# A change to a kernel

A Trainium2 kernel in Tile for eight cores. Each change is traced through the code before it is run; then its result is given, and at the end why.

## The inputs

From the reference program:

~~~python
D_MODEL = 1024
BATCH = 1
SEQ = 4096
DEPTH = 1
HEAD_DIM = 64
ATTN_WIDTH = D_MODEL // 2
N_ATTN_HEADS = ATTN_WIDTH // HEAD_DIM
SG_WIDTH = D_MODEL // 2
SG_GROUP_DIM = 64
N_SG_GROUPS = SG_WIDTH // SG_GROUP_DIM
SG_CHUNK = 128
MEM_WIDTH = D_MODEL // 2
N_MEM_HEADS = 4
MEM_HEAD_DIM = MEM_WIDTH // N_MEM_HEADS
N_MEM = 256
D_MIX = ATTN_WIDTH + SG_WIDTH + MEM_WIDTH
IN_WIDTHS = (ATTN_WIDTH, ATTN_WIDTH, ATTN_WIDTH, ATTN_WIDTH,
             2 * SG_WIDTH, SG_WIDTH,
             MEM_WIDTH, MEM_WIDTH)
IN_WIDTH = sum(IN_WIDTHS)
DILATED_CONFIGS = ((128, 1), (512, 4), (2048, 16))
BAND_BLOCK = 64
N_REL_BUCKETS = 32
REL_MAX_DISTANCE = 1024
EPS = 1e-6
NEG_BIG = -1e30
kernel_name = "hybrid_dilated_sgu_memory_layer"
_first_inputs = setup_float32
_narrow_inputs = setup_float32
~~~

The reference program's inputs, by name, type and shape, before any split over the cores:

~~~text
x: bfloat16 [1, 4096, 1024]
mem: bfloat16 [1, 256, 1024]
norm_g: bfloat16 [1, 1024]
mem_norm_g: bfloat16 [1, 1024]
w_in: bfloat16 [1, 1024, 4608]
sg_ln_g: bfloat16 [1, 512]
sg_ln_b: bfloat16 [1, 512]
sg_w: bfloat16 [1, 8, 128, 128]
sg_b: bfloat16 [1, 8, 128]
w_mem_kv: bfloat16 [1, 1024, 1024]
w_out: bfloat16 [1, 1536, 1024]
rel_bias: bfloat16 [32, 8]
final_norm_g: bfloat16 [1024]
~~~

## The kernel

This version passes the check below. Lines that stand in the diff are not repeated here, as marked.

~~~python
# ... lines 1 to 4 stand in the diff
F32 = mybir.dt.float32
BF = mybir.dt.bfloat16
ACT = mybir.ActivationFunctionType
ALU = mybir.AluOpType
AX = mybir.AxisListType
BIG = 1.0e30
GROUPS = [list(range(8))]
CFG = ((1, 1, 32), (4, 4, 8), (16, 16, 2))
def input_shard_spec():
    all8 = ("core_a", "core_b", "hbm")
    return {"rel_bias": (None, all8), "w_mem_kv": (None, None, all8)}
def _bucket(rel):
    half, max_exact = 16, 8
    ret = (rel > 0).astype(np.int32) * half
    n = np.abs(rel)
    large = max_exact + (np.log(np.maximum(n, 1).astype(np.float32) / max_exact)
                         / math.log(1024 / max_exact) * (half - max_exact)).astype(np.int32)
    large = np.minimum(large, half - 1)
    return (ret + np.where(n < max_exact, n, large)).astype(np.int32)
def _onehot():
    oh = np.zeros((32, 3 * 129), np.float32)
    rel = np.arange(129) - 64
    for c, (d, _, _) in enumerate(CFG):
        b = _bucket(rel * d)
        oh[b, c * 129 + np.arange(129)] = 1.0
# ... lines 30 to 90 stand in the diff
            r = wk.tile([128, n], F32, name=name + "r")
            nc.gpsimd.tensor_tensor(r[:], v[:], mhalf[:, 0:n], ALU.pow)
            return r
        hT = cst.tile([128, 8, 512], BF, name="hT")
        for t in range(4):
            junk = w1.tile([128, 1024], BF, name="junk")
            ssq = wk.tile([128, 1], F32, name="ssq")
            nc.scalar.activation(junk[:], xt[t][:], ACT.Square, accum_out=ssq[:])
            r = rstd_of(ssq[:], 1, 1.0 / 1024, "xr")
            xs = wk.tile([128, 1024], BF, name="xs")
            nc.vector.tensor_scalar(xs[:], xt[t][:], r[:], None, ALU.mult)
            tp = pt.tile([128, 8, 128], BF, name="pt")
            for k in range(8):
# ... lines 104 to 152 stand in the diff
        acc = pj.tile([128, 512], F32, name="pj")
        nc.tensor.matmul(acc[:, 0:387], rbB[:], oh[:], start=True, stop=True)
        vt = w1.tile([128, 3, 384], F32, name="fo")
        nc.gpsimd.memset(vt[:], BIG)
        nc.vector.tensor_copy(vt[:, :, 0:129], acc[:, 0:387].rearrange("p (c t) -> p c t", c=3))
        vtd = dr.tile([128 * 1152], F32, name="vtd")
        nc.gpsimd.dma_start(out=vtd[:].rearrange("(p f) -> p f", p=128), in_=vt[:].rearrange("p c t -> p (c t)"))
        Bt = cst.tile([128, 3, 256], F32, name="Bt")
        for c in range(3):
# ... lines 162 to 191 stand in the diff
                for ii in range(2):
                    i = 2 * h + ii
                    r, n = tiles[i]
                    lo, hi = kind[i]
                    q0 = r + d * 128 * n
                    k0 = r + d * (128 * n - 64 + lo)
                    nk = hi - lo
# ... lines 199 to 204 stand in the diff
                lo, hi = kind[i]
                nc.tensor.transpose(T[:, i, 0, :], p[:, i, 0:128], ident[:])
                nc.tensor.transpose(T[0:hi - 128, i, 1, :], p[:, i, 128:hi], ident[:])
            if all(k[1] == 192 for k in kind):
                nc.vector.tensor_copy(pT[:, :, 0, :], T[:, :, 0, :])
                nc.vector.tensor_copy(pT[0:64, :, 1, :], T[0:64, :, 1, :])
            elif any(k[1] == 192 for k in kind):
                nc.vector.tensor_copy(pT[:, 0:3], T[:, 0:3])
                nc.vector.tensor_copy(pT[:, 3, 0, :], T[:, 3, 0, :])
# ... lines 214 to 229 stand in the diff
            else:
# ... lines 231 to 242 stand in the diff
            nc.vector.tensor_tensor(f[:], M[:].unsqueeze(2).to_broadcast([128, 8, 3]), tv, ALU.subtract)
            nc.scalar.activation(f[:], f[:], ACT.Exp)
            fl = wk.tile([128, 8, 3], F32, name="fl")
            nc.vector.tensor_tensor(fl[:], f[:], lv, ALU.mult)
# ... lines 247 to 402 stand in the diff
                for i, k in enumerate((4, 5, 6, 7, 8, 9, 10, 11, 0, 1, 2, 3)):
                    nc.tensor.matmul(acc[:], yT[:, k, :], wo[k // 4][:, k % 4, 512 * n:512 * n + 512], start=(i == 0), stop=(i == 11))
                nc.vector.tensor_tensor(z[:, 512 * n:512 * n + 512], acc[:], xt[t][:, 512 * n:512 * n + 512], ALU.add)
            junk = w1.tile([128, 1024], BF, name="junk")
# ... lines 407 to 415 stand in the diff
            nc.sync.dma_start(out=out[0, 1024 * t:1024 * t + 1024, :].rearrange("(r p) c -> p r c", p=128), in_=og[:])
~~~

## The check

Each version is built for the chip and then run in the instruction-level simulator with its race detector on. The run must end, and the outputs must be finite and agree with the reference within bounds. A version can fail by a data race, a semaphore race, a deadlock, NaN or inf, wrong values, a read of memory that it has not written, or a refusal by the build. The simulator fills memory that was never written with NaN and refuses most reads of bytes that still belong to an earlier tile. Tile gives a tile its slot at its first write; tiles of one tag take their slots in the order in which the code first writes them, while other ready work may be reordered; a deadlock over slots is found when the kernel is built. The race detector takes semaphore waits and drains, with what follows from them, as order. Queue order serves between TensorE's matmuls and transposes, except in the row-tile case below; on another engine it does not order a compute instruction's write after an earlier compute instruction's read, whatever the distance. It also counts as data races, when nothing orders them, two engines on one PSUM bank and 32-partition quadrant, reads included; two matmuls from different row tiles of one tiling mode into one bank and quadrant; and two Pool instructions in which different Q7 cores both read or both write the same 16 partitions, the cores being counted from each operand's start partition. A wait on an engine's compute instruction covers its earlier compute instructions. Most reads of SBUF or PSUM bytes last written under another tensor's name are refused, padding included.

## Change 1, to the kernel above

~~~diff
--- before.py
+++ after.py
@@ -1,4 +1,5 @@
 import math
+from contextlib import ExitStack
 import numpy as np
 import concourse.bass as bass
 from concourse import mybir
@@ -30,61 +31,43 @@
     return oh
 def kernel(tc, ins, outs):
     nc = tc.nc
-    x, mem = ins["x"], ins["mem"]
+    x, mem, w_in = ins["x"], ins["mem"], ins["w_in"]
     out = outs[0]
-    from contextlib import ExitStack
     with ExitStack() as st:
         E = st.enter_context
         cst = E(tc.tile_pool(name="cst", bufs=1))
+        big = E(tc.tile_pool(name="big", bufs=2))
         wp = E(tc.tile_pool(name="wp", bufs=4))
         wk = E(tc.tile_pool(name="wk", bufs=2))
         w1 = E(tc.tile_pool(name="w1", bufs=1))
-        wk3 = E(tc.tile_pool(name="wk3", bufs=2))
+        wk3 = E(tc.tile_pool(name="wk3", bufs=3))
         pj = E(tc.tile_pool(name="pj", bufs=2, space=bass.MemoryType.PSUM))
-        ps = E(tc.tile_pool(name="ps", bufs=2, space=bass.MemoryType.PSUM))
+        ps = E(tc.tile_pool(name="ps", bufs=3, space=bass.MemoryType.PSUM))
         pt = E(tc.tile_pool(name="pt", bufs=2, space=bass.MemoryType.PSUM))
-        po = E(tc.tile_pool(name="po", bufs=2, space=bass.MemoryType.PSUM))
+        po = E(tc.tile_pool(name="po", bufs=1, space=bass.MemoryType.PSUM))
         dr = E(tc.tile_pool(name="dr", bufs=1, space=bass.MemoryType.DRAM))
         pid = nc.sync.partition_id()
+        def xrows(t):
+            return x[0, bass.ds(pid * 128 + 1024 * t, 128), :]
         xt = []
         for t in range(4):
             xx = cst.tile([128, 1024], BF, name=f"x{t}")
-            nc.sync.dma_start(out=xx[:], in_=x[0, bass.ds(pid * 128 + 1024 * t, 128), :])
+            nc.sync.dma_start(out=xx[:], in_=xrows(t))
             xt.append(xx)
-        w_in = ins["w_in"]
-        wqi = cst.tile([128, 8, 8, 2, 64], BF, name="bigA")
-        for kh in range(2):
-            wqk = wp.tile([128, 4, 1024], BF, name="w")
-            nc.sync.dma_start(out=wqk[:], in_=w_in[0, 512 * kh:512 * kh + 512, 0:1024].rearrange("(k p) n -> p k n", p=128))
-            for k in range(4):
-                nc.vector.tensor_copy(wqi[:, 4 * kh + k].rearrange("p s a e -> p a s e"),
-                                      wqk[:, k, :].rearrange("p (a s e) -> p a s e", a=2, s=8))
-        def wload(name, c0, n=512):
-            w = wp.tile([128, 8, n], BF, name="w")
-            nc.sync.dma_start(out=w[:], in_=w_in[0, :, c0:c0 + n].rearrange("(k p) n -> p k n", p=128))
+        def wload(c0, eng=None):
+            w = wp.tile([128, 8, 512], BF, name="w")
+            (eng or nc.sync).dma_start(out=w[:], in_=w_in[0, :, c0:c0 + 512].rearrange("(k p) n -> p k n", p=128))
             return w
-        wv = wload("wv", 1024)
+        wq = wload(0)
+        wk_ = wload(512)
+        wv = wload(1024)
         eye = nc.inline_tensor(np.eye(128, dtype=np.float32))
         ident = cst.tile([128, 128], BF, name="ident")
         nc.gpsimd.dma_start(ident[:], eye[:])
         gT = cst.tile([128, 8], BF, name="gT")
         nc.gpsimd.dma_start(gT[:], ins["norm_g"][0].rearrange("(k p) -> p k", p=128))
-        mgT = cst.tile([128, 8], BF, name="mgT")
-        nc.gpsimd.dma_start(mgT[:], ins["mem_norm_g"][0].rearrange("(k p) -> p k", p=128))
-        oh_d = nc.inline_tensor(_onehot())
-        oh = cst.tile([32, 387], BF, name="oh")
-        nc.gpsimd.dma_start(oh[:], oh_d[:])
-        rb = cst.tile([32, 1], BF, name="rb")
-        nc.gpsimd.dma_start(rb[:], ins["rel_bias"][:, :])
-        qks_d = nc.inline_tensor(np.where(np.arange(128) < 64, -0.125, 1.0).astype(np.float32).reshape(128, 1))
-        qks = cst.tile([128, 1], F32, name="qks")
-        nc.gpsimd.dma_start(qks[:], qks_d[:])
         mhalf = cst.tile([128, 4], F32, name="mhalf")
         nc.gpsimd.memset(mhalf[:], -0.5)
-        memx = cst.tile([128, 2, 1024], BF, name="memx")
-        nc.gpsimd.dma_start(memx[:], mem[0].rearrange("(m p) d -> p m d", p=128))
-        wm = cst.tile([128, 8, 128], BF, name="wm")
-        nc.gpsimd.dma_start(wm[:], ins["w_mem_kv"][0].rearrange("(k p) n -> p k n", p=128))
         def rstd_of(ssq, n, scale, name):
             v = wk.tile([128, n], F32, name=name + "v")
             nc.vector.tensor_scalar(v[:], ssq, scale, 1e-6, ALU.mult, ALU.add)
@@ -104,49 +87,62 @@
                 nc.tensor.transpose(tp[:, k, :], xs[:, 128 * k:128 * k + 128], ident[:])
             nc.vector.tensor_tensor(hT[:, :, 128 * t:128 * t + 128], tp[:],
                                     gT[:].unsqueeze(2).to_broadcast([128, 8, 128]), ALU.mult)
-        sq = cst.tile([128, 8, 768], BF, name="bigB")
-        for s in range(8):
-            acc = pj.tile([128, 512], F32, name="pj")
-            for k in range(8):
-                lw = wqi[:, k, s].rearrange("p a e -> p (a e)")
-                nc.tensor.matmul(acc[:], lw, hT[:, k, :], start=(k == 0), stop=(k == 7))
-            nc.vector.tensor_scalar(sq[:, s, 0:512], acc[:], qks[:], None, ALU.mult)
+        sqk = big.tile([64, 8, 2, 512], BF, name="big")
+        QKT = cst.tile([64, 2, 4, 8, 128], BF, name="QKT")
+        V_d = dr.tile([4096, 64], BF, name="V_d")
+        bigB = big.tile([128, 8192], BF, name="big")
+        sv = bigB[:, 0:2048].rearrange("p (s t e) -> p s t e", s=8, t=4)
+        memx = bigB[:, 2048:4096].rearrange("p (m d) -> p m d", m=2)
+        hmT = bigB[:, 4096:6144].rearrange("p (k m) -> p k m", k=8)
+        wm = bigB[:, 6144:7168].rearrange("p (k n) -> p k n", k=8)
+        for a, w in ((0, wq), (1, wk_)):
+            for b in range(4):
+                acc = pj.tile([128, 512], F32, name="pj")
+                for k in range(8):
+                    nc.tensor.matmul(acc[:], w[:, k, 128 * b:128 * b + 128], hT[:, k, :], start=(k == 0), stop=(k == 7))
+                sc = -0.125 if a == 0 else 1.0
+                nc.scalar.mul(sqk[:, 2 * b, a, :], acc[0:64, :], sc)
+                nc.vector.tensor_scalar(sqk[:, 2 * b + 1, a, :], acc[64:128, :], sc, None, ALU.mult)
         for t in range(4):
             acc = pj.tile([128, 512], F32, name="pj")
             for k in range(8):
                 nc.tensor.matmul(acc[:], hT[:, k, 128 * t:128 * t + 128], wv[:, k, :], start=(k == 0), stop=(k == 7))
-            nc.scalar.copy(sq[:, :, 512 + 64 * t:576 + 64 * t], acc[:].rearrange("p (s e) -> p s e", s=8))
-        rq = dr.tile([8, 128, 768], BF, name="rq")
-        with tc.collective(replica_groups=GROUPS, shared_outs=[rq[:]], sems=1) as cc:
-            inc = cc.remote_dma_broadcast_einops(rq[:], sq[:], remote_sem=cc.sems[0], rearrange="R p S c -> S R p c")
-            cc.wait_inc(cc.sems[0], inc, acquire=[rq[:]])
-        QT = cst.tile([64, 4, 8, 128], BF, name="QT")
-        KT = cst.tile([64, 4, 8, 128], BF, name="KT")
-        for t in range(4):
-            for dst, p0 in ((QT, 0), (KT, 64)):
-                nc.sync.dma_start(out=dst[:, t], in_=rq[:, p0:p0 + 64, 128 * t:128 * t + 128].rearrange("r e i -> e r i"))
-        QTf = QT[:].rearrange("e t r i -> e (t r i)")
-        KTf = KT[:].rearrange("e t r i -> e (t r i)")
-        V1 = cst.tile([128, 1, 33, 65], BF, name="V1")
-        V4 = cst.tile([128, 4, 9, 65], BF, name="V4")
-        V16 = cst.tile([128, 16, 3, 65], BF, name="V16")
-        for V in (V1, V4, V16):
+            eng = nc.scalar.copy if t % 2 else nc.vector.tensor_copy
+            eng(sv[:, :, t, :], acc[:].rearrange("p (s e) -> p s e", s=8))
+        with tc.collective(replica_groups=GROUPS, shared_outs=[QKT[:]], sems=1) as cc:
+            inc = cc.remote_dma_broadcast_einops(
+                QKT[:].rearrange("e a t r i -> e (a t) r i"), sqk[:].rearrange("e s a (t i) -> e s (a t) i", t=4),
+                remote_sem=cc.sems[0], rearrange="R e S t i -> S e t R i")
+            cc.wait_inc(cc.sems[0], inc, acquire=[QKT[:]])
+        with tc.collective(replica_groups=GROUPS, shared_outs=[V_d[:]], sems=1) as cc:
+            inc = cc.remote_dma_broadcast_einops(
+                V_d[:].rearrange("(t r p) e -> t r p e", t=4, r=8), sv,
+                remote_sem=cc.sems[0], rearrange="R p S t e -> S t R p e")
+            cc.wait_inc(cc.sems[0], inc, acquire=[V_d[:]])
+        QTf = QKT[:, 0].rearrange("e t r i -> e (t r i)")
+        KTf = QKT[:, 1].rearrange("e t r i -> e (t r i)")
+        V1 = cst.tile([128, 33, 1, 65], BF, name="V1")
+        V4 = cst.tile([128, 9, 4, 65], BF, name="V4")
+        V16 = cst.tile([128, 3, 16, 65], BF, name="V16")
+        Vs = (V1, V4, V16)
+        for V in Vs:
             nc.gpsimd.memset(V[:, :, :, 64:65], 1.0)
-            nc.gpsimd.memset(V[0:64, :, 0, 0:64], 0.0)
-        rqf = rq[:].rearrange("r p c -> (r p) c")
-        for t in range(4):
-            vc = rqf[:, 512 + 64 * t:576 + 64 * t]
-            v1 = vc.rearrange("(r h p) e -> h p r e", h=2, p=64)
-            nc.sync.dma_start(out=V1[0:64, 0, 8 * t + 1:8 * t + 9, 0:64], in_=v1[1])
-            nc.sync.dma_start(out=V1[64:128, 0, 8 * t:8 * t + 8, 0:64], in_=v1[0])
-            v4 = vc.rearrange("(mm h p r) e -> h mm p r e", mm=2, h=2, p=64, r=4)
-            for mm in range(2):
-                nc.sync.dma_start(out=V4[0:64, :, 2 * t + mm + 1, 0:64], in_=v4[1, mm])
-                nc.sync.dma_start(out=V4[64:128, :, 2 * t + mm, 0:64], in_=v4[0, mm])
-            v16 = vc.rearrange("(p r) e -> p r e", r=16)
-            m, p0 = ((0, 64), (1, 0), (1, 64), (2, 0))[t]
-            nc.sync.dma_start(out=V16[p0:p0 + 64, :, m, 0:64], in_=v16)
-        Vs = (V1, V4, V16)
+            nc.gpsimd.memset(V[0:64, 0, :, 0:64], 0.0)
+        for t, (m, p0) in enumerate(((0, 64), (1, 0), (1, 64), (2, 0))):
+            eng = nc.sync if t % 2 else nc.scalar
+            eng.dma_start(out=V16[p0:p0 + 64, m, :, 0:64], in_=V_d[1024 * t:1024 * t + 1024].rearrange("(p r) e -> p r e", r=16))
+        v1 = V_d[:].rearrange("(m h p) e -> h p m e", h=2, p=64)
+        nc.sync.dma_start(out=V1[64:128, 0:32, 0, 0:64], in_=v1[0])
+        nc.scalar.dma_start(out=V1[0:64, 1:33, 0, 0:64], in_=v1[1])
+        v4 = V_d[:].rearrange("(m h p r) e -> h r p m e", m=8, h=2, r=4)
+        for r in range(4):
+            nc.sync.dma_start(out=V4[64:128, 0:8, r, 0:64], in_=v4[0, r])
+            nc.scalar.dma_start(out=V4[0:64, 1:9, r, 0:64], in_=v4[1, r])
+        oh_d = nc.inline_tensor(_onehot())
+        oh = cst.tile([32, 387], BF, name="oh")
+        nc.gpsimd.dma_start(oh[:], oh_d[:])
+        rb = cst.tile([32, 1], BF, name="rb")
+        nc.gpsimd.dma_start(rb[:], ins["rel_bias"][:, :])
         rbB = cst.tile([32, 128], BF, name="rbB")
         nc.vector.memset(rbB[:], -1.0)
         nc.vector.tensor_scalar(rbB[:], rbB[:], rb[:], None, ALU.mult)
@@ -162,30 +158,164 @@
             a = vtd[384 * c:384 * c + 127 * 1151 + 256]
             src = bass.AP(tensor=a.tensor, offset=a.offset, ap=[[1151, 128], [1, 256]])
             nc.gpsimd.dma_start(out=Bt[:, c, :], in_=src)
-        wu, wvv = wload("wu", 2048), wload("wvv", 2560)
-        u_, vvb = [], []
-        for t in range(4):
-            for nm, w in (("u", wu), ("vv", wvv)):
-                acc = pj.tile([128, 512], F32, name="pj")
-                for k in range(8):
-                    nc.tensor.matmul(acc[:], hT[:, k, 128 * t:128 * t + 128], w[:, k, :], start=(k == 0), stop=(k == 7))
-                g = cst.tile([128, 512], BF, name=f"{nm}{t}")
-                nc.scalar.activation(g[:], acc[:], ACT.Gelu_apprx_tanh)
-                (u_ if nm == "u" else vvb).append(g)
+        mgT = cst.tile([128, 8], BF, name="mgT")
+        nc.gpsimd.dma_start(mgT[:], ins["mem_norm_g"][0].rearrange("(k p) -> p k", p=128))
+        nc.gpsimd.dma_start(memx, mem[0].rearrange("(m p) d -> p m d", p=128))
+        nc.gpsimd.dma_start(wm, ins["w_mem_kv"][0].rearrange("(k p) n -> p k n", p=128))
+        mssq = wk.tile([128, 2], F32, name="mssq")
+        for m in range(2):
+            junk = w1.tile([128, 1024], BF, name="junk")
+            nc.scalar.activation(junk[:], memx[:, m, :], ACT.Square, accum_out=mssq[:, m:m + 1])
+        mr = rstd_of(mssq[:], 2, 1.0 / 1024, "mr")
+        for m in range(2):
+            xs = wk.tile([128, 1024], BF, name="xs")
+            nc.vector.tensor_scalar(xs[:], memx[:, m, :], mr[:, m:m + 1], None, ALU.mult)
+            tp = pt.tile([128, 8, 128], BF, name="pt")
+            for k in range(8):
+                nc.tensor.transpose(tp[:, k, :], xs[:, 128 * k:128 * k + 128], ident[:])
+            nc.vector.tensor_tensor(hmT[:, :, 128 * m:128 * m + 128], tp[:],
+                                    mgT[:].unsqueeze(2).to_broadcast([128, 8, 128]), ALU.mult)
+        acc = pj.tile([128, 512], F32, name="pj")
+        for k in range(8):
+            nc.tensor.matmul(acc[:, 0:256], wm[:, k, :], hmT[:, k, :], start=(k == 0), stop=(k == 7))
+        kvs = cst.tile([128, 256], BF, name="kvs")
+        nc.scalar.copy(kvs[:], acc[:, 0:256])
+        kvT = cst.tile([128, 8, 256], BF, name="kvT")
+        with tc.collective(replica_groups=GROUPS, shared_outs=[kvT[:]], sems=1) as cc:
+            inc = cc.remote_dma_broadcast_einops(kvT[:], kvs[:], remote_sem=cc.sems[0], repeat="R p m -> S p R m")
+            cc.wait_inc(cc.sems[0], inc, acquire=[kvT[:]])
+        vm = cst.tile([128, 2, 4, 129], BF, name="vm")
+        nc.gpsimd.memset(vm[:, :, :, 128:129], 1.0)
+        sgw = cst.tile([128, 8, 128], BF, name="sgw")
+        nc.gpsimd.dma_start(sgw[:], ins["sg_w"][0].rearrange("g p q -> p g q"))
+        sgb = cst.tile([128, 8], BF, name="sgb")
+        nc.gpsimd.dma_start(sgb[:], ins["sg_b"][0].rearrange("g p -> p g"))
+        lng = cst.tile([128, 512], BF, name="lng")
+        lnb = cst.tile([128, 512], BF, name="lnb")
+        nc.gpsimd.dma_start(lng[:], ins["sg_ln_g"][0:1, :].to_broadcast([128, 512]))
+        nc.gpsimd.dma_start(lnb[:], ins["sg_ln_b"][0:1, :].to_broadcast([128, 512]))
+        tp = pt.tile([128, 8, 128], BF, name="pt")
+        for g in range(8):
+            nc.tensor.transpose(tp[:, g, :], sgw[:, g, :], ident[:])
+        sgT = cst.tile([128, 8, 128], BF, name="sgT")
+        nc.vector.tensor_copy(sgT[:], tp[:])
+        def proj(w, t):
+            acc = pj.tile([128, 512], F32, name="pj")
+            for k in range(8):
+                nc.tensor.matmul(acc[:], hT[:, k, 128 * t:128 * t + 128], w[:, k, :], start=(k == 0), stop=(k == 7))
+            return acc
+        def gate(w, t, name):
+            acc = proj(w, t)
+            th = wk.tile([128, 512], F32, name="tf")
+            nc.scalar.activation(th[:], acc[:], ACT.Tanh, scale=0.5)
+            g = wk.tile([128, 512], BF, name=name)
+            nc.vector.scalar_tensor_tensor(g[:], th[:], 1.0, acc[:], ALU.add, ALU.mult)
+            return g
+        ya = [cst.tile([128, 8, 64], BF, name=f"ya{t}") for t in range(4)]
+        ym = [cst.tile([128, 512], BF, name=f"ym{t}") for t in range(4)]
+        ys = [cst.tile([128, 512], BF, name=f"ys{t}") for t in range(4)]
+        wvv, wu, wgs = wload(2560), wload(2048), wload(3072)
+        for t in range(4):
+            vv = wk.tile([128, 512], BF, name="vv")
+            nc.scalar.activation(vv[:], proj(wvv, t)[:], ACT.Gelu_apprx_tanh)
+            bs = wk.tile([128, 6], F32, name="bs")
+            nc.vector.bn_stats(bs[:], vv[:])
+            mv = wk.tile([128, 2], F32, name="mv")
+            nc.vector.bn_aggr(mv[:], bs[:])
+            r = rstd_of(mv[:, 1:2], 1, 1.0, "lr")
+            vh = wk.tile([128, 512], BF, name="vh")
+            nc.vector.tensor_scalar(vh[:], vv[:], mv[:, 0:1], r[:], ALU.subtract, ALU.mult)
+            nc.vector.tensor_tensor(vh[:], vh[:], lng[:], ALU.mult)
+            nc.vector.tensor_tensor(vh[:], vh[:], lnb[:], ALU.add)
+            u = wk.tile([128, 512], BF, name="u")
+            nc.scalar.activation(u[:], proj(wu, t)[:], ACT.Gelu_apprx_tanh)
+            gs = gate(wgs, t, "gs")
+            ug = wk.tile([128, 512], BF, name="ug")
+            nc.vector.tensor_tensor(ug[:], u[:], gs[:], ALU.mult)
+            acc = pj.tile([128, 512], F32, name="pj")
+            for g in range(8):
+                nc.tensor.matmul(acc[:, 64 * g:64 * g + 64], sgT[:, g, :], vh[:, 64 * g:64 * g + 64], start=True, stop=True)
+            mx = wk.tile([128, 8, 64], F32, name="tf")
+            nc.vector.tensor_tensor(mx[:], acc[:].rearrange("p (g e) -> p g e", g=8), sgb[:].unsqueeze(2).to_broadcast([128, 8, 64]), ALU.add)
+            nc.vector.scalar_tensor_tensor(ys[t][:], mx[:].rearrange("p g e -> p (g e)"), 0.5, ug[:], ALU.mult, ALU.mult)
+        qmT = cst.tile([128, 4, 512], BF, name="qmT")
+        def mem_kv_unit():
+            tp = pt.tile([128, 8, 128], BF, name="pt")
+            for h in range(4):
+                for m in range(2):
+                    nc.tensor.transpose(tp[:, 4 * m + h, :], kvT[:, 4 + h, 128 * m:128 * m + 128], ident[:])
+            for m in range(2):
+                nc.vector.tensor_copy(vm[:, m, :, 0:128], tp[:, 4 * m:4 * m + 4, :])
+        def qm_unit(wqm, h):
+            acc = pj.tile([128, 512], F32, name="pj")
+            for k in range(8):
+                nc.tensor.matmul(acc[:], wqm[:, k, 128 * h:128 * h + 128], hT[:, k, :], start=(k == 0), stop=(k == 7))
+            nc.scalar.mul(qmT[:, h, :], acc[:], -(128.0 ** -0.5))
+        def mem_unit(t, gm, h2):
+            S = ps.tile([128, 2, 256], F32, name="S")
+            for hh in range(2):
+                h = 2 * h2 + hh
+                nc.tensor.matmul(S[:, hh, :], qmT[:, h, 128 * t:128 * t + 128], kvT[:, h, :], start=True, stop=True)
+            mt = wk.tile([128, 2], F32, name="mmt")
+            nc.vector.tensor_reduce(mt[:], S[:], AX.X, ALU.min)
+            p = wk.tile([128, 2, 256], BF, name="mp")
+            for hh in range(2):
+                nc.scalar.activation(p[:, hh, :], S[:, hh, :], ACT.Exp, bias=mt[:, hh:hh + 1], scale=-1.0)
+            yield
+            T = pt.tile([128, 4, 128], BF, name="pt")
+            for hh in range(2):
+                for m in range(2):
+                    nc.tensor.transpose(T[:, 2 * hh + m, :], p[:, hh, 128 * m:128 * m + 128], ident[:])
+            pT = wk.tile([128, 4, 128], BF, name="mpT")
+            nc.scalar.copy(pT[:], T[:])
+            yield
+            o = po.tile([128, 2, 129], F32, name="o")
+            for hh in range(2):
+                h = 2 * h2 + hh
+                for m in range(2):
+                    nc.tensor.matmul(o[:, hh, :], pT[:, 2 * hh + m, :], vm[:, m, h, :], start=(m == 0), stop=(m == 1))
+            rl = wk.tile([128, 2], F32, name="rl")
+            nc.vector.reciprocal(rl[:], o[:, :, 128])
+            for hh in range(2):
+                h = 2 * h2 + hh
+                nc.vector.scalar_tensor_tensor(ym[t][:, 128 * h:128 * h + 128], o[:, hh, 0:128], rl[:, hh:hh + 1],
+                                               gm[:, 128 * h:128 * h + 128], ALU.mult, ALU.mult)
+        gas = [cst.tile([128, 512], BF, name=f"ga{t}") for t in range(4)]
+        def filler():
+            wqm = wload(3584)
+            wgm = wload(4096)
+            mem_kv_unit()
+            for h in range(4):
+                qm_unit(wqm, h)
+                yield
+            wga = wload(1536)
+            for t in range(4):
+                gm = gate(wgm, t, "gm")
+                yield
+                yield from mem_unit(t, gm, 0)
+                yield
+                yield from mem_unit(t, gm, 1)
+                yield
+            for t in range(4):
+                g = gate(wga, t, "gm")
+                nc.gpsimd.tensor_copy(gas[t][:], g[:])
+                yield
         OD = dr.tile([4096, 3, 34], F32, name="OD")
-        def att_group(c, tiles):
+        pL = [cst.tile([128, 4, 256], BF, name=f"pL{i}") for i in range(2)]
+        for p in pL:
+            nc.gpsimd.memset(p[:, :, 0:64], 0.0)
+        nl = [0]
+        def att_S(c, tiles):
             d, R, NM = CFG[c]
-            V = Vs[c]
-            os_ = wk3.tile([128, 4, 34], F32, name="os")
+            kind = [(64 if n == 0 else 0, 192 if n == NM - 1 else 256) for r, n in tiles]
             mt = wk3.tile([128, 4], F32, name="mt")
-            p = wk3.tile([128, 4, 256], BF, name="p")
-            kind = []
-            for i, (r, n) in enumerate(tiles):
-                lo = 64 if n == 0 else 0
-                hi = 192 if n == NM - 1 else 256
-                kind.append((lo, hi))
-                if lo:
-                    nc.gpsimd.memset(p[:, i, 0:64], 0.0)
+            if all(k[0] for k in kind):
+                p = pL[nl[0] % 2]
+                nl[0] += 1
+            else:
+                p = wk3.tile([128, 4, 256], BF, name="p")
+                if kind[0][0]:
+                    nc.gpsimd.memset(p[:, 0, 0:64], 0.0)
             for h in range(2):
                 S = ps.tile([128, 2, 256], F32, name="S")
                 s2 = wk3.tile([128, 2, 256], F32, name="s2")
@@ -199,6 +329,9 @@
                     nc.tensor.matmul(S[:, ii, lo:hi], QTf[:, q0:q0 + 127 * d + 1:d], KTf[:, k0:k0 + (nk - 1) * d + 1:d], start=True, stop=True)
                     nc.vector.tensor_tensor_reduce(s2[:, ii, lo:hi], S[:, ii, lo:hi], Bt[:, c, lo:hi], 1.0, 3.0e38, ALU.add, ALU.min, mt[:, i:i + 1])
                     nc.scalar.activation(p[:, i, lo:hi], s2[:, ii, lo:hi], ACT.Exp, bias=mt[:, i:i + 1], scale=-1.0)
+            return c, tiles, kind, mt, p
+        def att_T(stt):
+            c, tiles, kind, mt, p = stt
             T = pt.tile([128, 4, 2, 128], BF, name="pt")
             pT = wk3.tile([128, 4, 2, 128], BF, name="pT")
             for i in range(4):
@@ -214,16 +347,20 @@
                 nc.vector.tensor_copy(pT[0:64, 3, 1, :], T[0:64, 3, 1, :])
             else:
                 nc.vector.tensor_copy(pT[:], T[:])
+            return c, tiles, kind, mt, pT
+        def att_O(stt):
+            c, tiles, kind, mt, pT = stt
+            d, R, NM = CFG[c]
+            V = Vs[c]
+            os_ = wk3.tile([128, 4, 34], F32, name="os")
             o = po.tile([128, 4, 65], F32, name="o")
             for i, (r, n) in enumerate(tiles):
-                hi = kind[i][1]
-                kp = hi - 128
-                nc.tensor.matmul(o[:, i, :], pT[:, i, 0, :], V[:, r, n, :], start=True, stop=False)
-                nc.tensor.matmul(o[:, i, :], pT[0:kp, i, 1, :], V[0:kp, r, n + 1, :], start=False, stop=True)
-            nc.vector.tensor_copy(os_[:, :, 0:32].bitcast(BF), o[:, :, 0:64])
-            lm = os_[:, :, 32:34]
-            nc.vector.tensor_copy(lm[:, :, 0:1], o[:, :, 64:65])
-            nc.vector.tensor_copy(lm[:, :, 1:2], mt[:].unsqueeze(2))
+                kp = kind[i][1] - 128
+                nc.tensor.matmul(o[:, i, :], pT[:, i, 0, :], V[:, n, r, :], start=True, stop=False)
+                nc.tensor.matmul(o[:, i, :], pT[0:kp, i, 1, :], V[0:kp, n + 1, r, :], start=False, stop=True)
+            nc.scalar.copy(os_[:, :, 0:32].bitcast(BF), o[:, :, 0:64])
+            nc.vector.tensor_copy(os_[:, :, 32:33], o[:, :, 64:65])
+            nc.gpsimd.tensor_copy(os_[:, :, 33:34], mt[:].unsqueeze(2))
             r0, n0 = tiles[0]
             if d == 1:
                 dst = OD[128 * n0:128 * n0 + 512, c, :].rearrange("(t p) e -> p t e", p=128)
@@ -231,12 +368,10 @@
                 base = d * 128 * n0
                 dst = OD[base:base + 128 * d, c, :].rearrange("(p r) e -> p r e", r=d)[:, r0:r0 + 4, :]
             nc.sync.dma_start(out=dst, in_=os_[:])
-        ya = [cst.tile([128, 8, 64], BF, name=f"ya{t}") for t in range(4)]
         def merge(t):
             L = w1.tile([128, 8, 3, 34], F32, name="L")
             nc.sync.dma_start(out=L[:], in_=OD[1024 * t:1024 * t + 1024].rearrange("(j p) c e -> p j c e", p=128))
-            lm = L[:, :, :, 32:34]
-            lv, tv = lm[:, :, :, 0], lm[:, :, :, 1]
+            lv, tv = L[:, :, :, 32], L[:, :, :, 33]
             M = wk.tile([128, 8], F32, name="M")
             nc.vector.tensor_reduce(M[:], tv, AX.X, ALU.min)
             f = wk.tile([128, 8, 3], F32, name="f")
@@ -247,156 +382,50 @@
             ls = wk.tile([128, 8], F32, name="ls")
             nc.vector.tensor_reduce(ls[:], fl[:], AX.X, ALU.add)
             nc.vector.reciprocal(ls[:], ls[:])
-            nc.vector.tensor_tensor(f[:], f[:], ls[:].unsqueeze(2).to_broadcast([128, 8, 3]), ALU.mult)
+            nc.vector.scalar_tensor_tensor(f[:], f[:], 0.5, ls[:].unsqueeze(2).to_broadcast([128, 8, 3]), ALU.mult, ALU.mult)
             fo = w1.tile([128, 8, 3, 64], F32, name="fo")
             nc.vector.tensor_tensor(fo[:], L[:, :, :, 0:32].bitcast(BF), f[:].unsqueeze(3).to_broadcast([128, 8, 3, 64]), ALU.mult)
-            a1 = w1.tile([128, 8, 64], F32, name="a1")
-            nc.vector.tensor_tensor(a1[:], fo[:, :, 0, :], fo[:, :, 1, :], ALU.add)
+            nc.vector.tensor_tensor(fo[:, :, 0, :], fo[:, :, 0, :], fo[:, :, 1, :], ALU.add)
             at = wk.tile([128, 8, 64], BF, name="at")
-            nc.vector.tensor_tensor(at[:], a1[:], fo[:, :, 2, :], ALU.add)
+            nc.vector.tensor_tensor(at[:], fo[:, :, 0, :], fo[:, :, 2, :], ALU.add)
             with tc.collective(replica_groups=GROUPS, shared_outs=[ya[t][:]], sems=1) as cc:
                 inc = cc.remote_dma_broadcast_einops(ya[t][:], at[:], remote_sem=cc.sems[0], rearrange="R p S e -> S p R e")
                 cc.wait_inc(cc.sems[0], inc, acquire=[ya[t][:]])
+        sched = []
         for t in range(4):
             if t % 2 == 0:
-                for g in range(4):
-                    att_group(2, [(4 * g + i, t // 2) for i in range(4)])
-            for g in range(2):
-                att_group(0, [(0, 8 * t + 4 * g + i) for i in range(4)])
-            for g in range(2):
-                att_group(1, [(i, 2 * t + g) for i in range(4)])
-            merge(t)
-        mssq = wk.tile([128, 2], F32, name="mssq")
-        for m in range(2):
-            junk = w1.tile([128, 1024], BF, name="junk")
-            nc.scalar.activation(junk[:], memx[:, m, :], ACT.Square, accum_out=mssq[:, m:m + 1])
-        mr = rstd_of(mssq[:], 2, 1.0 / 1024, "mr")
-        hmT = cst.tile([128, 8, 256], BF, name="hmT")
-        for m in range(2):
-            xs = wk.tile([128, 1024], BF, name="xs")
-            nc.vector.tensor_scalar(xs[:], memx[:, m, :], mr[:, m:m + 1], None, ALU.mult)
-            tp = pt.tile([128, 8, 128], BF, name="pt")
-            for k in range(8):
-                nc.tensor.transpose(tp[:, k, :], xs[:, 128 * k:128 * k + 128], ident[:])
-            nc.vector.tensor_tensor(hmT[:, :, 128 * m:128 * m + 128], tp[:],
-                                    mgT[:].unsqueeze(2).to_broadcast([128, 8, 128]), ALU.mult)
-        acc = pj.tile([128, 512], F32, name="pj")
-        for k in range(8):
-            nc.tensor.matmul(acc[:, 0:256], wm[:, k, :], hmT[:, k, :], start=(k == 0), stop=(k == 7))
-        kvs = cst.tile([128, 256], BF, name="kvs")
-        nc.scalar.copy(kvs[:], acc[:, 0:256])
-        kvT = cst.tile([128, 8, 256], BF, name="memx")
-        with tc.collective(replica_groups=GROUPS, shared_outs=[kvT[:]], sems=1) as cc:
-            inc = cc.remote_dma_broadcast_einops(kvT[:], kvs[:], remote_sem=cc.sems[0], repeat="R p m -> S p R m")
-            cc.wait_inc(cc.sems[0], inc, acquire=[kvT[:]])
-        vm = cst.tile([128, 2, 4, 129], BF, name="vm")
-        nc.gpsimd.memset(vm[:, :, :, 128:129], 1.0)
-        tp = pt.tile([128, 8, 128], BF, name="pt")
-        for h in range(4):
-            for m in range(2):
-                nc.tensor.transpose(tp[:, 4 * m + h, :], kvT[:, 4 + h, 128 * m:128 * m + 128], ident[:])
-        for m in range(2):
-            nc.vector.tensor_copy(vm[:, m, :, 0:128], tp[:, 4 * m:4 * m + 4, :])
-        wqm = wload("wqm", 3584)
-        late = cst.tile([128, 12, 512], BF, name="bigB")
-        qmT = late[:, 0:4, :]
-        for h in range(4):
-            acc = pj.tile([128, 512], F32, name="pj")
-            for k in range(8):
-                nc.tensor.matmul(acc[:], wqm[:, k, 128 * h:128 * h + 128], hT[:, k, :], start=(k == 0), stop=(k == 7))
-            nc.scalar.mul(qmT[:, h, :], acc[:], -(128.0 ** -0.5))
-        def gate(w, t, name):
-            acc = pj.tile([128, 512], F32, name="pj")
-            for k in range(8):
-                nc.tensor.matmul(acc[:], hT[:, k, 128 * t:128 * t + 128], w[:, k, :], start=(k == 0), stop=(k == 7))
-            th = wk.tile([128, 512], F32, name="tf")
-            nc.scalar.activation(th[:], acc[:], ACT.Tanh, scale=0.5)
-            nc.vector.tensor_scalar(th[:], th[:], 1.0, 0.5, ALU.add, ALU.mult)
-            g = (cst if name == "ga" else wk).tile([128, 512], BF, name=f"{name}{t}" if name == "ga" else name)
-            nc.vector.tensor_tensor(g[:], th[:], acc[:], ALU.mult)
-            return g
-        ym = [late[:, 4 + t, :] for t in range(4)]
-        wgm = wload("wgm", 4096)
-        for t in range(4):
-            gm = gate(wgm, t, "gm")
-            for h2 in range(2):
-                S = ps.tile([128, 2, 256], F32, name="S")
-                for hh in range(2):
-                    h = 2 * h2 + hh
-                    nc.tensor.matmul(S[:, hh, :], qmT[:, h, 128 * t:128 * t + 128], kvT[:, h, :], start=True, stop=True)
-                mt = wk.tile([128, 2], F32, name="mmt")
-                nc.vector.tensor_reduce(mt[:], S[:], AX.X, ALU.min)
-                p = wk.tile([128, 2, 256], BF, name="mp")
-                for hh in range(2):
-                    nc.scalar.activation(p[:, hh, :], S[:, hh, :], ACT.Exp, bias=mt[:, hh:hh + 1], scale=-1.0)
-                T = pt.tile([128, 4, 128], BF, name="pt")
-                for hh in range(2):
-                    for m in range(2):
-                        nc.tensor.transpose(T[:, 2 * hh + m, :], p[:, hh, 128 * m:128 * m + 128], ident[:])
-                pT = wk.tile([128, 4, 128], BF, name="mpT")
-                nc.vector.tensor_copy(pT[:], T[:])
-                o = po.tile([128, 2, 129], F32, name="o")
-                for hh in range(2):
-                    h = 2 * h2 + hh
-                    for m in range(2):
-                        nc.tensor.matmul(o[:, hh, :], pT[:, 2 * hh + m, :], vm[:, m, h, :], start=(m == 0), stop=(m == 1))
-                rl = wk.tile([128, 2], F32, name="rl")
-                nc.vector.reciprocal(rl[:], o[:, :, 128])
-                for hh in range(2):
-                    h = 2 * h2 + hh
-                    nc.vector.scalar_tensor_tensor(ym[t][:, 128 * h:128 * h + 128], o[:, hh, 0:128], rl[:, hh:hh + 1],
-                                                   gm[:, 128 * h:128 * h + 128], ALU.mult, ALU.mult)
-        sgw = cst.tile([128, 8, 128], BF, name="sgw")
-        nc.gpsimd.dma_start(sgw[:], ins["sg_w"][0].rearrange("g p q -> p g q"))
-        sgb = cst.tile([128, 8], BF, name="sgb")
-        nc.gpsimd.dma_start(sgb[:], ins["sg_b"][0].rearrange("g p -> p g"))
-        lng = cst.tile([128, 512], BF, name="lng")
-        lnb = cst.tile([128, 512], BF, name="lnb")
-        nc.gpsimd.dma_start(lng[:], ins["sg_ln_g"][0:1, :].to_broadcast([128, 512]))
-        nc.gpsimd.dma_start(lnb[:], ins["sg_ln_b"][0:1, :].to_broadcast([128, 512]))
-        tp = pt.tile([128, 8, 128], BF, name="pt")
-        for g in range(8):
-            nc.tensor.transpose(tp[:, g, :], sgw[:, g, :], ident[:])
-        sgT = cst.tile([128, 8, 128], BF, name="sgT")
-        nc.vector.tensor_copy(sgT[:], tp[:])
-        ys = [late[:, 8 + t, :] for t in range(4)]
-        wgs = wload("wgs", 3072)
-        for t in range(4):
-            gs = gate(wgs, t, "gs")
-            ug = wk.tile([128, 512], BF, name="ug")
-            nc.vector.tensor_tensor(ug[:], u_[t][:], gs[:], ALU.mult)
-            bs = wk.tile([128, 6], F32, name="bs")
-            nc.vector.bn_stats(bs[:], vvb[t][:])
-            mv = wk.tile([128, 2], F32, name="mv")
-            nc.vector.bn_aggr(mv[:], bs[:])
-            r = rstd_of(mv[:, 1:2], 1, 1.0, "lr")
-            vh = wk.tile([128, 512], BF, name="vh")
-            nc.vector.tensor_scalar(vh[:], vvb[t][:], mv[:, 0:1], r[:], ALU.subtract, ALU.mult)
-            nc.vector.tensor_tensor(vh[:], vh[:], lng[:], ALU.mult)
-            nc.vector.tensor_tensor(vh[:], vh[:], lnb[:], ALU.add)
-            acc = pj.tile([128, 512], F32, name="pj")
-            for g in range(8):
-                nc.tensor.matmul(acc[:, 64 * g:64 * g + 64], sgT[:, g, :], vh[:, 64 * g:64 * g + 64], start=True, stop=True)
-            mx = wk.tile([128, 8, 64], F32, name="tf")
-            nc.vector.tensor_tensor(mx[:], acc[:].rearrange("p (g e) -> p g e", g=8), sgb[:].unsqueeze(2).to_broadcast([128, 8, 64]), ALU.add)
-            nc.vector.tensor_tensor(ys[t], mx[:].rearrange("p g e -> p (g e)"), ug[:], ALU.mult)
-        wga = wload("wga", 1536)
+                sched += [(2, [(4 * g + i, t // 2) for i in range(4)], None) for g in range(4)]
+            sched += [(0, [(0, 8 * t + 4 * g + i) for i in range(4)], None) for g in range(2)]
+            sched += [(1, [(i, 2 * t + g) for i in range(4)], t if g == 1 else None) for g in range(2)]
+        fill = filler()
+        pend_T = pend_O = None
+        for c, tiles, mg in sched + [(None, None, None)] * 2:
+            cur = att_S(c, tiles) + (mg,) if c is not None else None
+            next(fill, None)
+            if pend_O is not None:
+                att_O(pend_O[:5])
+                if pend_O[5] is not None:
+                    merge(pend_O[5])
+            pend_O = att_T(pend_T[:5]) + (pend_T[5],) if pend_T is not None else None
+            pend_T = cur
+            next(fill, None)
+        for _ in fill:
+            pass
         wo = []
         for k3 in range(3):
             wo.append(wp.tile([128, 4, 1024], BF, name="w"))
             nc.sync.dma_start(out=wo[k3][:], in_=ins["w_out"][0, 512 * k3:512 * k3 + 512, :].rearrange("(k p) n -> p k n", p=128))
         fg = cst.tile([128, 1024], BF, name="fg")
         nc.gpsimd.dma_start(fg[:], ins["final_norm_g"][:].unsqueeze(0).to_broadcast([128, 1024]))
-        gas = [gate(wga, t, "ga") for t in range(4)]
         for t in range(4):
             yg = wk.tile([128, 512], BF, name="yg")
             nc.vector.tensor_tensor(yg[:], ya[t][:].rearrange("p r e -> p (r e)"), gas[t][:], ALU.mult)
-            yT = w1.tile([128, 12, 128], BF, name="yT")
+            yT = wk.tile([128, 12, 128], BF, name="yT")
             for b, src in ((1, ys[t]), (2, ym[t]), (0, yg)):
                 tp = pt.tile([128, 4, 128], BF, name="pt")
                 for k in range(4):
                     nc.tensor.transpose(tp[:, k, :], src[:, 128 * k:128 * k + 128], ident[:])
-                nc.vector.tensor_copy(yT[:, 4 * b:4 * b + 4, :], tp[:])
+                nc.scalar.copy(yT[:, 4 * b:4 * b + 4, :], tp[:])
             z = w1.tile([128, 1024], F32, name="fo")
             for n in range(2):
                 acc = pj.tile([128, 512], F32, name="pj")
@@ -407,9 +436,9 @@
             ssq = wk.tile([128, 1], F32, name="ssq")
             nc.scalar.activation(junk[:], z[:], ACT.Square, accum_out=ssq[:])
             r = rstd_of(ssq[:], 1, 1.0 / 1024, "fr")
-            ob = wk.tile([128, 1024], BF, name="ob")
+            ob = wk.tile([128, 1024], BF, name="xs")
             nc.vector.scalar_tensor_tensor(ob[:], z[:], r[:], fg[:], ALU.mult, ALU.mult)
-            og = cst.tile([128, 8, 1024], BF, name="bigA")
+            og = big.tile([128, 8, 1024], BF, name="big")
             with tc.collective(replica_groups=GROUPS, shared_outs=[og[:]], sems=1) as cc:
                 inc = cc.remote_dma_broadcast_einops(og[:], ob[:], remote_sem=cc.sems[0], repeat="R p c -> S p R c")
                 cc.wait_inc(cc.sems[0], inc, acquire=[og[:]])
~~~

### Trace

**1. Hunks in order.**
- Imports: `ExitStack` moves to the top.
- Pools: new `big` (2 slots), `wk3` 2→3, `ps` 2→3, `po` 2→1.
- Loads: `wqi` and `qks` go; `wq`, `wk_` and `wv` use tag `w`.
- Projection: new `sqk`, `QKT`, `V_d`, and `bigB` carved into `sv`, `memx`, `hmT`, `wm`. Two collectives replace one.
- `V1`, `V4`, `V16` become [128, n, r, 65].
- The memory K/V and SGU phases move before attention. Memory queries, memory units and attention gates become `filler()`.
- Attention splits into `att_S`, `att_T`, `att_O`, with two standing tiles `pL`.
- `gate` loses its 0.5, `merge` and `ys` gain one, and `og` moves to tag `big`.

**2. PSUM.** Banks are `pj` 2 + `ps` 3 + `pt` 2 + `po` 1 = 8. The largest tiles are `[128, 8, 128]` BF and `[128, 2, 256]` F32, each 2048 bytes, one bank. `o` is at most 4·65·4 = 1040 bytes. The eight banks are exactly used.

**3. Q/K projection.** Trip a=0, b=0 reads q columns 0–127: rows 0–63 go to `sqk[:, 0, 0]`, rows 64–127 to `sqk[:, 1, 0]`. Trip a=1, b=3 gives heads 6 and 7 of K. Could ScalarE and VectorE collide on `acc`? They read partitions 0–63 and 64–127, different quadrants of one bank, which the Trainium skill's PSUM page measures as clean. The scales -0.125 and 1.0 equal the removed `qks` constants.

**4. Exchange layout.** In `sqk`, a steps 512 and t steps 128, so `(a t)` merges with step 128. In `QKT`, a steps 4096 and t steps 1024, so it merges too. `"R e S t i -> S e t R i"` puts rank R's columns at 1024t + 128R + i, matching `xrows`. `V_d` rows `(t r p)` give the same positions. Each collective has its own semaphore and acquires its destination before local readers. `sv` is written in full for t=0..3 before it is sent.

**5. V tiles.** For d=1, n=5, the window starts at key 576. Slot 5 rows 0–63 need keys 576–639, which is m=4, h=1, written by `V1[0:64, 1:33]`. Rows 64–127 need 640–703, m=5, h=0, written by `V1[64:128, 0:32]`. At n=31, `kp` is 64, so the unwritten `V1[64:128, 32]` data is not read. For d=16, t=0..3 fill (slot 0, upper), (1, lower), (1, upper), (2, lower), as j = 0, 64, 128, 192 require. For d=4, `(m h p r)` with m=8 gives p=64 and the same pattern. Slot 0's lower half is zeroed by `V[0:64, 0, :, 0:64]`, and column 64 is set to one everywhere.

**6. Probabilities.** All four lo=64 occurs for the four d=16 groups at n=0 and for d=4 at n=0. These take `pL[0]`, `pL[1]`, `pL[0]`, `pL[1]`, `pL[0]`. Columns 0–63 stay zero, and the Exp writes only 64–255. Reuse of a `pL` tile after its transposes is an ordinary tracked dependency. For d=1, n=0 only tile 0 has lo=64, and `p[:, 0, 0:64]` is cleared. No unwritten column reaches a transpose.

**7. Can slots wait in a circle?** `w` is written in the order wq, wk_, wv, wvv, wu, wgs, wqm, wgm, wga, then three `wo`. `wga` replaces `wu`, finished in the SGU loop. The `wo` tiles replace `wgs`, `wqm` and `wgm`, all consumed once `for _ in fill` ends. At steady state three groups are in flight: `mt` lives from S to O, and three `wk3` slots hold it. `att_O` of the oldest group is written before the next `att_S`, and each later group needs nothing from it except its slot. `o` is allocated and read out inside one unit, never across a `yield`. In `big`, `sqk` then `bigB`, then `og` four times; their readers end earlier.

**8. Space.** Constants come to about 91.8 KB, `big` 32768, `wp` 32768, `wk` about 2·17.9 KB, `w1` 2048+6144+3264 = 11456, `wk3` 3·6704 = 20112. The total is close to 225 KB per partition, against 229376 active bytes. The Trainium skill's SBUF page counts about 212992 usable after the descriptor scratch. The old version sums to about 211 KB, below either figure. Whether this build reserves the full 16 KiB is not printed. This stays open as a real rival: with the full reservation the build would refuse.

**9. The halving of the gates.** The old gate computed `nc.vector.tensor_scalar(th[:], th[:], 1.0, 0.5, ALU.add, ALU.mult)` and then multiplied by `acc`: 0.5·(tanh(a/2)+1)·a, which is SiLU. The new gate is `scalar_tensor_tensor(g[:], th[:], 1.0, acc[:], ALU.add, ALU.mult)`, exactly twice that. Each of the three users must then halve once.
- SGU: `ug` is doubled; `ys` multiplies by 0.5. Closed.
- Attention: `gas` is doubled; `merge` uses `scalar_tensor_tensor(f[:], f[:], 0.5, ...)`. Closed.
- Memory: `ym` is `o[:, hh, 0:128]` times `rl` times `gm`. `rl` is the reciprocal of `o[:, :, 128]`, the sum of probabilities against `vm` column 128. A value of 2.0 there would halve the result, but the line is `nc.gpsimd.memset(vm[:, :, :, 128:129], 1.0)`.

**10. Is there a halving further along the memory path?** `kvs` is a plain copy, `vm[:, m, :, 0:128]` is a plain copy, and `pT` is `nc.scalar.copy`. `qmT` scales scores only, by the old constant. `yT[:, 8:12]` is a plain copy of `ym[t]`, and `wo[2]` is loaded unscaled. Nothing divides by two. With a true gated value v, `ym` holds 2v on every row, every head and every core. `z` adds it to x and the other two branches, so the final norm cannot cancel a factor on one branch alone.

**11. Remaining places.** `os_` columns 0–31, 32 and 33 are written by ScalarE, VectorE and GpSimd; the GpSimd input `mt` is in SBUF, which is legal. In `merge`, the in-place `fo[:, :, 0, :]` sum has identical input and output addresses. `ob` under tag `xs` has the same shape.

**12. Weighing.** The layouts, orders and slots close. Two concerns remain. The space total lies between the usable and the active figure, and would be met first if the whole scratch is reserved. The doubled memory branch is certain on every schedule once the kernel builds, finite, and follows wholly from printed lines. The forecast is wrong values, with a build refusal over space as the rival.

Verdict before the run: it gives wrong values (chance of passing: 4 in 100).

### Result

The version was refused by the build.

~~~text
ValueError: Not enough space for pool "wk3" with 19.6875 kb per partition, max_allocated=0 in MemoryType.SB. There was 7.40625 kb per partition left
Pool allocated at kernel.py:54
~~~

## Trying a fix

Step 8 found this as its rival: with the scratch reserved, `wk3` needs 3·6720 bytes, the message's 19.6875 kb, against its 7.40625 kb left, so 12576 bytes are short. Tags whose uses never overlap can share slots. Steps 9 and 10 name the second fault, the undivided memory gate.

~~~diff
--- before.py
+++ after.py
@@ -186,5 +186,5 @@
             cc.wait_inc(cc.sems[0], inc, acquire=[kvT[:]])
         vm = cst.tile([128, 2, 4, 129], BF, name="vm")
-        nc.gpsimd.memset(vm[:, :, :, 128:129], 1.0)
+        nc.gpsimd.memset(vm[:, :, :, 128:129], 2.0)
         sgw = cst.tile([128, 8, 128], BF, name="sgw")
         nc.gpsimd.dma_start(sgw[:], ins["sg_w"][0].rearrange("g p q -> p g q"))
@@ -259,5 +259,5 @@
             mt = wk.tile([128, 2], F32, name="mmt")
             nc.vector.tensor_reduce(mt[:], S[:], AX.X, ALU.min)
-            p = wk.tile([128, 2, 256], BF, name="mp")
+            p = wk.tile([128, 2, 256], BF, name="vv")
             for hh in range(2):
                 nc.scalar.activation(p[:, hh, :], S[:, hh, :], ACT.Exp, bias=mt[:, hh:hh + 1], scale=-1.0)
@@ -267,5 +267,5 @@
                 for m in range(2):
                     nc.tensor.transpose(T[:, 2 * hh + m, :], p[:, hh, 128 * m:128 * m + 128], ident[:])
-            pT = wk.tile([128, 4, 128], BF, name="mpT")
+            pT = wk.tile([128, 4, 128], BF, name="vh")
             nc.scalar.copy(pT[:], T[:])
             yield
@@ -387,5 +387,5 @@
             nc.vector.tensor_tensor(fo[:], L[:, :, :, 0:32].bitcast(BF), f[:].unsqueeze(3).to_broadcast([128, 8, 3, 64]), ALU.mult)
             nc.vector.tensor_tensor(fo[:, :, 0, :], fo[:, :, 0, :], fo[:, :, 1, :], ALU.add)
-            at = wk.tile([128, 8, 64], BF, name="at")
+            at = wk.tile([128, 8, 64], BF, name="u")
             nc.vector.tensor_tensor(at[:], fo[:, :, 0, :], fo[:, :, 2, :], ALU.add)
             with tc.collective(replica_groups=GROUPS, shared_outs=[ya[t][:]], sems=1) as cc:
@@ -416,10 +416,10 @@
             wo.append(wp.tile([128, 4, 1024], BF, name="w"))
             nc.sync.dma_start(out=wo[k3][:], in_=ins["w_out"][0, 512 * k3:512 * k3 + 512, :].rearrange("(k p) n -> p k n", p=128))
-        fg = cst.tile([128, 1024], BF, name="fg")
+        fg = cst.tile([128, 1024], BF, name="sgw")
         nc.gpsimd.dma_start(fg[:], ins["final_norm_g"][:].unsqueeze(0).to_broadcast([128, 1024]))
         for t in range(4):
-            yg = wk.tile([128, 512], BF, name="yg")
+            yg = wk.tile([128, 512], BF, name="ug")
             nc.vector.tensor_tensor(yg[:], ya[t][:].rearrange("p r e -> p (r e)"), gas[t][:], ALU.mult)
-            yT = wk.tile([128, 12, 128], BF, name="yT")
+            yT = wk.tile([128, 12, 128], BF, name="tf")
             for b, src in ((1, ys[t]), (2, ym[t]), (0, yg)):
                 tp = pt.tile([128, 4, 128], BF, name="pt")
~~~

Four shared 1024-byte tags in `wk` free 8192 bytes, `yT` under `tf` frees 4096 and `fg` under `sgw` 2048: 14336 against 12576 needed, leaving 1760. Each newcomer is first written after the old tag's last use in code and is written in full before it is read, so no slot circle forms. The 2.0 column halves the memory branch. The remaining risk is a fault in the exchanges that the refusal hid. Chance of passing: 82 in 100.

The patched version passed the check.

The pass confirms that the pools now fit and that the outputs stay within bounds; the patched version was not run on a chip. The patch cures both faults and keeps every new pool size. It gives up separate slots for `mp`, `mpT`, `at`, `yg`, `yT` and `fg`, which adds waits on the earlier tiles of those tags. No run tested the 2.0 in `vm` alone; halving `rl` would also serve.

## Why change 1 failed

The deciding rule is the size on the Trainium skill's SBUF page: 224 KiB active less 16 KiB of descriptor scratch, about 208 KiB or 212992 bytes per partition.

Each slot is padded to 32 bytes. Before the pool that was refused, the printed tiles sum to `cst` 92032, `big` 32768, `wp` 32768, `wk` 2·18112 = 36224 and `w1` 11456, together 205248. The space reported as left implies 205408 used if the limit is 212992; 160 bytes stay unaccounted for.

Before the change the kernel summed to 211552, with `wk3` at two slots, and fitted by about 1.3 KB. The change adds 13856.

For the values, a factor taken out of `gate` has to come back once on each branch that uses it. Before the change the 0.5 inside `gate` served all of them.

On a chip. The build refuses this version, so no program exists and nothing reaches a chip.

The trace in hindsight. Step 8 raised the right fault and left it open. It formed a total "close to 225 KB", cited "about 212992 usable after the descriptor scratch", and then wrote "Whether this build reserves the full 16 KiB is not printed." The total exceeded the cited usable figure by about 12 KB, so the page already pointed to refusal. Step 12 ranked the fault in the values above one that stops the build first.

Step 8's `wk3` figure, 3·6704, omits padding: `mt` takes 32 bytes rather than 16. Its 211 KB for the old kernel is right, and should have warned that only about 1.3 KB was free.

Steps 9 and 10 found a second fault that the code supports, though no run reached it: the doubled memory branch. The patched version closes it with 2.0 in column 128 of `vm`, the value that step 9 names.

To carry over. When a change adds pool slots and resident tiles to a nearly full kernel, sum every tag padded to 32 bytes times its slots and hold it against the usable 208 KiB, not the 224 KiB active. A space overflow refuses the build and so comes before any fault in the values.
